# A change to a kernel

A Trainium2 kernel in raw Bass. Each change is traced through the code before it is run; then its result is given, and at the end why.

## The inputs

From the reference program:

~~~python
D_MODEL = 2048
BATCH = 1
SEQ = 256
DEPTH = 1
CHUNK = 64
RET_WIDTH = D_MODEL // 2
RET_HEADS = 8
RET_HEAD_DIM = RET_WIDTH // RET_HEADS
SSM_WIDTH = D_MODEL - RET_WIDTH
SSM_GROUP = 16
SSM_GROUPS = SSM_WIDTH // SSM_GROUP
SSM_STATE = 64
D_FF = -(-8 * D_MODEL // (3 * 256)) * 256
IN_WIDTH = 4 * RET_WIDTH + SSM_WIDTH
ROPE_BASE = 10000.0
EPS = 1e-6
kernel_name = "hybrid_retention_s5_block"
_drawn_inputs = setup_inputs
def setup_inputs(seed: int = 0) -> dict:
    key = jax.random.key(seed)
    ks = jax.random.split(key, 24)
    f32 = jnp.float32
    L = DEPTH
    def nrm(k, shape, scale):
        return jax.random.normal(k, shape, f32) * scale
    def gain(k, shape):
        return 1.0 + 0.02 * jax.random.normal(k, shape, f32)
    n = jnp.arange(SSM_STATE, dtype=f32)
    return {
        "x": nrm(ks[0], (BATCH, SEQ, D_MODEL), 1.0),
        "norm_mix_g": gain(ks[1], (L, D_MODEL)),
        "w_in": nrm(ks[2], (L, D_MODEL, IN_WIDTH), D_MODEL ** -0.5),
        "ret_gn_g": gain(ks[3], (L, RET_WIDTH)),
        "ssm_a_re": -0.5 + 0.01 * nrm(ks[4], (L, SSM_GROUPS, SSM_STATE), 1.0),
        "ssm_a_im": math.pi * n + 0.01 * nrm(ks[5], (L, SSM_GROUPS, SSM_STATE), 1.0),
        "ssm_log_dt": jax.random.uniform(ks[6], (L, SSM_GROUPS), f32, math.log(1e-3), math.log(1e-1)),
        "ssm_b_re": nrm(ks[7], (L, SSM_GROUPS, SSM_STATE, SSM_GROUP), (2 * SSM_GROUP) ** -0.5),
        "ssm_b_im": nrm(ks[8], (L, SSM_GROUPS, SSM_STATE, SSM_GROUP), (2 * SSM_GROUP) ** -0.5),
        "ssm_c_re": nrm(ks[9], (L, SSM_GROUPS, SSM_GROUP, SSM_STATE), (2 * SSM_STATE) ** -0.5),
        "ssm_c_im": nrm(ks[10], (L, SSM_GROUPS, SSM_GROUP, SSM_STATE), (2 * SSM_STATE) ** -0.5),
        "ssm_d": nrm(ks[11], (L, SSM_WIDTH), 1.0),
        "ssm_w_glu": nrm(ks[12], (L, SSM_WIDTH, SSM_WIDTH), SSM_WIDTH ** -0.5),
        "ssm_b_glu": nrm(ks[13], (L, SSM_WIDTH), 0.01),
        "ssm_out_g": gain(ks[14], (L, SSM_WIDTH)),
        "w_out": nrm(ks[15], (L, D_MODEL, D_MODEL), D_MODEL ** -0.5),
        "norm_ffn_g": gain(ks[16], (L, D_MODEL)),
        "w_gate": nrm(ks[17], (L, D_MODEL, D_FF), D_MODEL ** -0.5),
        "w_up": nrm(ks[18], (L, D_MODEL, D_FF), D_MODEL ** -0.5),
        "w_down": nrm(ks[19], (L, D_FF, D_MODEL), D_FF ** -0.5),
        "norm_final_g": gain(ks[20], (D_MODEL,)),
    }
def setup_inputs(seed=0):
    import zlib
    import numpy as np
    out = dict(_drawn_inputs(seed))
    spreads = {}
    factors = {'norm_mix_g': 2.801,
     'ret_gn_g': 54.652,
     'ssm_a_re': 200.0,
     'ssm_b_glu': 45.616,
     'ssm_out_g': 100.96,
     'norm_ffn_g': 18.974,
     'norm_final_g': 23.685,
     'ssm_a_im': 44.008,
     'ssm_log_dt': 45.848,
     'ssm_b_re': 61.48,
     'ssm_b_im': 60.192,
     'ssm_c_re': 60.696,
     'ssm_c_im': 61.384}
    for name, (base, spread) in spreads.items():
        noise = np.random.default_rng([zlib.crc32(name.encode()), seed]).standard_normal(out[name].shape)
        drawn = base * np.exp(spread * noise) if base else spread * noise
        out[name] = __import__('jax').numpy.asarray(drawn.astype(out[name].dtype))
    for name, factor in factors.items():
        out[name] = (out[name] * factor).astype(out[name].dtype)
    return out
~~~

## The kernel

This version passes the check below. Parts that the changes do not touch are left out, as marked.

~~~python
from contextlib import ExitStack
import numpy as np
import concourse.bass as bass
from concourse import mybir
P = 128
D_MODEL = 2048
SEQ = 256
TOK = SEQ // P
CHUNK = 64
HEADS = 8
HEAD_DIM = 128
RET_W = D_MODEL // 2
GROUPS, STATE, CH = 64, 64, 16
D_FF = -(-8 * D_MODEL // (3 * 256)) * 256
IN_W = 5 * RET_W
KB = D_MODEL // P
NCOL = 512
EPS = 1e-6
LOC, NCH = 8, 32
KPAD = 2 * LOC - 1
RAW = 4
SPL = 4
CK = 2 * NCOL
GRP = KB // 2
IN_COLS = [8, 9, 4, 5, 0, 2, 1, 3, 6, 7]
N_IN = len(IN_COLS) * GRP
N_GLU = 8
N_OUT = 16
GLU0 = N_IN
RET0 = GLU0 + N_GLU
SSM0 = RET0 + N_OUT
FFN0 = SSM0 + N_OUT
FG = D_FF // NCOL
LOOP0 = FFN0 + 2 * GRP
TURN = 3 * GRP
TAIL0 = LOOP0 + TURN * (FG - 1)
# ... lines 37 to 40 left out
V_MIX, V_FFN, V_BGLU, V_OUTG, V_RETG, V_SGN, V_TURN, V_COUNT = 0, 16, 32, 40, 48, 56, 58, 59
N_VEC = V_COUNT + 32
BG = 8
NB = GROUPS // BG
# ... lines 45 to 50 left out
U_TR = (12, 19)
WB_AT = (13, 15, 18, 20, 22, 24, 26, 28)
TR_AT = (15, 17, 21, 23, 25, 27, 29, 31)
V_AT = (21, 23, 25, 27, 29, 31, 33, 35)
LAST_V_AT = V_AT[-1] + 2
# ... lines 56 to 62 left out
K_AT = (33, 38, 40, 44, 49, 52, 57, 62)
Y_AT = (43, 47, 49, 53, 57, 65, 67, 71)
# ... lines 65 to 76 left out
Y1T_MM = (70, 72, 74, 76)
Y1T_OUT = (74, 76, 78, 80)
Y1T_AT = (79, 84)
GLU_ORDER = ((0, 0), (1, 0), (0, 1), (1, 1), (2, 0), (2, 1), (3, 0), (3, 1))
GLU_END = (3, 4, 6, 8)
# ... lines 82 to 87 stand in the diff
        return ctx.enter_context(nc.sbuf_tensor(name, shape, dt))
    def overlay(*layers):
        made, size = {}, 0
        for layer in layers:
            with ExitStack() as scope:
                for name, shape, dt in layer:
                    made[name] = scope.enter_context(nc.sbuf_tensor(name, shape, dt))
                size = max(size, sum(4 * int(np.prod(s[1:])) for _, s, _ in layer))
        sb("room_" + layers[0][0][0], [P, size // 4])
        return made
    def sem(name):
        return ctx.enter_context(nc.semaphore(name))
    with ctx:
        raw = sb("raw", [P, RAW, CK])
        w_hi = sb("w_hi", [P, SPL, CK], F32R)
        w_lo = sb("w_lo", [P, SPL, CK], F32R)
# ... lines 104 to 114 left out
        x2, state, swapped, kT, warm = (m[k] for k in ("x2", "state", "swapped", "kT", "warm"))
# ... lines 116 to 119 left out
        m = overlay([("u_loc", [P, GROUPS, NCH], F32)],
                    [("ffE_hi", [P, 4, SEQ], F32R), ("ffE_lo", [P, 4, SEQ], F32R)])
        u_loc, ffE_hi, ffE_lo = (m[k] for k in ("u_loc", "ffE_hi", "ffE_lo"))
        m = overlay(
            [("v", [P, TOK, RET_W], F32), ("sg", [P, TOK, RET_W], F32)],
            [("below_uT", [P, TOK, RET_W], F32), ("uT", [P, 8, SEQ], F32)],
            [("below_cosB", [P, TOK, RET_W], F32), ("cosB", [P, HALF, NCH], F32), ("sinB", [P, HALF, NCH], F32)],
            [("below_y1", [P, TOK, RET_W], F32), ("y1", [P, 2, LOC, HB, 2, CH], F32)],
            [("x_tok", [P, TOK, D_MODEL], F32)],
            [("g_final", [P, D_MODEL], F32)],
        )
# ... lines 131 to 146 stand in the diff
             ("wb0", [P, BG, LOC, CH], F32), ("below_wb1", [P, P], F32),
             ("wb1", [P, BG, LOC, CH], F32), ("wb2", [P, BG, LOC, CH], F32)],
            [("xT", [P, KB, SEQ], F32)],
            [("y1B_hi", [P, 4, SEQ], F32R), ("y1B_lo", [P, 4, SEQ], F32R), ("between", [P, 8, SEQ], F32),
             ("y1A_hi", [P, 4, SEQ], F32R), ("y1A_lo", [P, 4, SEQ], F32R)],
            [("h2B_hi", [P, 8, SEQ], F32R), ("h2B_lo", [P, 8, SEQ], F32R)],
        )
        y1A_hi, y1A_lo, y1B_hi, y1B_lo, cl, k_tab, decays, wb_t, xT, h2B_hi, h2B_lo = (
            m[k] for k in ("y1A_hi", "y1A_lo", "y1B_hi", "y1B_lo", "cl", "k_tab", "decays", "wb_t", "xT",
# ... lines 156 to 161 stand in the diff
            [("dec", [P, 2, TOK, SEQ], F32), ("sT", [P, 2, TOK, SEQ], F32)],
        )
        wbT, dec, sT = (m[k] for k in ("wbT", "dec", "sT"))
        cl_slots = [cl[:, i] for i in range(CBUF)] + [m["cl_extra"][:]]
        cl_t = sb("cl_t", [P, BG, LOC + 1, CH])
        kst = sb("kst", [P, 2, 2, KPAD * CH])
        vec = sb("vec", [P, N_VEC])
        ident = sb("ident", [P, P])
        ones = sb("ones", [P, 1])
        par = sb("par", [P, 3, GROUPS])
        dsk = sb("dsk", [P, GROUPS // 4])
# ... lines 173 to 180 left out
        ss4 = sb("ss4", [P, 2, 4, TOK])
        rstd = sb("rstd", [P, 5, TOK])
# ... lines 183 to 186 left out
        ps = ctx.enter_context(nc.psum_tensor("ps", [P, 8, NCOL], F32))
        R_MIX, R_SSM, R_FFN, R_FIN = range(4)
# ... lines 189 to 200 left out
        d_vec, d_par, d_rope, d_dsk, d_ident, d_xres, d_gfin, d_out = (sem(n) for n in (
            "d_vec", "d_par", "d_rope", "d_dsk", "d_ident", "d_xres", "d_gfin", "d_out"))
        names = (
            "high_done low_done pe_done xh_ready xl_ready proj_free dve_step pool_step angles_ready turn_step decays_ready scanned state_ready "
            "const_ready warm_ready table_ready c_ready ss_ready rstd_mix_ready rstd_ssm_ready rstd_ffn_ready rstd_fin_ready dt_ready trig_in_ready "
# ... lines 206 to 212 stand in the diff
        block = ctx.enter_context(nc.Block())
        def in_col(n):
            return IN_COLS[n // GRP]
        def chunk_source(n):
# ... lines 217 to 219 left out
            elif n < RET0:
                pair, half_ = GLU_ORDER[n - GLU0]
                return A["ssm_w_glu"][4 * P * half_:4 * P * (half_ + 1), SEQ * pair:SEQ * (pair + 1)
# ... lines 223 to 254 left out
        def _(sp):
            def load(n, src, turn=None):
                slot = n % RAW
                if turn is not None:
                    sp.wait_ge(S["low_done"], turn * TURN + (n - RAW + 1))
                elif n >= RAW:
                    sp.wait_ge(S["low_done"], n - RAW + 1)
                glu = turn is None and GLU0 <= n < RET0
                sp.dma_start((raw4 if glu else raw2)[:, slot], src).then_inc(d_raw[slot], 16)
            def load_decay(h):
                if h < 2:
                    sp.wait_ge(S["y_mm"], 3)
                else:
                    sp.wait_ge(S["sT_ready"], h - 1)
                sp.dma_start(dec[:, h % 2], A["decay"][h]).then_inc(d_dec[h % 2], 16)
            def before(n):
                if n < KB // 2:
                    sp.dma_start(xT[:, 2 * n:2 * n + 2], A["xT"][:, 2 * n:2 * n + 2]).then_inc(d_xT[n], 16)
                for t in range(TOK):
                    if n == 6 + 2 * t:
                        sp.dma_start(x_tok[:, t], A["x_tok"][:, t]).then_inc(d_xtok[t], 16)
                if n == 9:
                    sp.dma_start(ident[:], A["ident"]).then_inc(d_ident, 16)
                if n == 10:
                    sp.dma_start(b_re[:, 0:GROUPS], A["bc"][:, 0]).then_inc(d_b, 16)
                    sp.dma_start(b_im[:], A["bc"][:, 1]).then_inc(d_b, 16)
                if n == 13:
                    sp.dma_start(c_tab[:], A["bc"][:, 2:4]).then_inc(d_c, 16)
# ... lines 283 to 289 stand in the diff
                    if n == DECAY_LOAD[h]:
                        load_decay(h)
                if n == GLU0 + 9:
                    sp.wait_ge(S["y1T_mm"], 4)
                    sp.wait_ge(S["score_mm"], HEADS)
                    sp.dma_start(x2[:], A["x_tok"]).then_inc(d_xres, 16)
# ... lines 296 to 298 left out
            sp.wait_ge(S["ret_ready"], 2)
            sp.dma_start(g_final[:], A["g_final"]).then_inc(d_gfin, 16)
            with sp.Fori(0, FG - 1) as j:
                for c in range(TURN):
                    if c < 2 * GRP:
                        w = A["w_gate"] if c < GRP else A["w_up"]
                        k = 2 * (c % GRP)
                        src = w[k * P:(k + 2) * P, bass.ds((j + 1) * NCOL, NCOL)]
                    else:
                        col, k = divmod(c - 2 * GRP, 2)
                        src = A["w_down"][bass.ds(j * (4 * P) + 2 * k * P, 2 * P), col * NCOL:(col + 1) * NCOL]
                    load(LOOP0 + c, src.rearrange("(b p) n -> p b n", p=P), turn=j)
            for c in range(GRP):
                col, k = divmod(c, 2)
# ... lines 313 to 324 stand in the diff
                if turn is None:
                    act.wait_ge(d_raw[n % RAW], 16 * (n // RAW + 1))
                    if n >= SPL:
                        act.wait_ge(S["pe_done"], n - SPL + 1)
                    s = n
                else:
                    s = at
                    act.wait_ge(d_raw[s % RAW], turn * (16 * TURN // RAW) + 16 * (s // RAW + 1))
                    act.wait_ge(S["pe_done"], turn * TURN + (s - SPL + 1))
                nc.scalar.activation(w_hi[:, s % SPL], raw[:, s % RAW], ACT.Copy).then_inc(S["high_done"], 1)
# ... lines 335 to 344 left out
            nc.scalar.activation(half[:, 0:1], warm[:, 0:1], ACT.Copy).then_inc(S["table_ready"], 1)
            def ret_out(p):
                act.wait_ge(S["head_mm"], 2 * p + 2)
                nc.scalar.activation(ret[:, 2 * p:2 * p + 2].rearrange("p h s -> p (h s)"), ps[:, 7],
                                     ACT.Copy).then_inc(S["out_free"], 1)
            def turn_table(h, step):
# ... lines 351 to 354 left out
                else:
# ... lines 356 to 360 left out
                    else:
                        act.wait_ge(S["const_ready"], 1)
# ... lines 363 to 371 left out
            def side(n):
                gi, r = divmod(n - 4 - (GRP - 1), GRP)
                if n in (9, 10):
# ... lines 375 to 378 left out
                    nc.scalar.activation(ps[:, 4:8], x_tok[:, t].rearrange("p (a b) -> p a b", a=4), ACT.Square,
                                         accum_out=ss[:, R_MIX, t:t + 1]).then_inc(S["ss_ready"], 1)
                if n == 16:
                    act.wait_ge(d_c, 16)
                    for x, scale in ((0, vec[:, V_SGN + 1:V_SGN + 2]), (1, -1.0)):
                        c_flat = c_tab[:, x].rearrange("p g c -> p (g c)")
                        nc.scalar.activation(c_flat, c_flat, ACT.Copy, scale=scale).then_inc(S["c_ready"], 1)
                if n == 8:
                    act.wait_ge(S["trig_in_ready"], 1)
                    nc.scalar.activation(scr[:, 6], scr[:, 4], ACT.Sin).then_inc(S["trig_ready"], 1)
                    nc.scalar.activation(scr[:, 7], scr[:, 4], ACT.Sin, scale=0.5).then_inc(S["trig_ready"], 1)
                evac = (n - 4 - (GRP - 1)) // GRP if r == 0 and n != SG_DUE - 5 else 8 if n == SG_DUE else -1
                if 0 <= evac < len(IN_COLS):
# ... lines 392 to 396 left out
                    for t in range(TOK):
                        src = ps[:, 2 * (gi % 2) + t]
                        scale = rstd[:, R_MIX, t:t + 1]
                        half_ = (c % 2) * NCOL
# ... lines 401 to 406 left out
                        else:
                            dst, func = qs[:, t], ACT.Copy
                            if gi == 4 and t == 0:
                                act.wait_ge(S["wb_ready"], NB)
# ... lines 411 to 414 left out
                        nc.scalar.activation(dst, src, func, scale=scale).then_inc(S["proj_free"], 1)
                for h in range(2):
                    if n == U_TR[h] + 4:
                        act.wait_ge(S["uT_mm"], h + 1)
                        nc.scalar.activation(uT[:, 4 * h:4 * h + 4].rearrange("p (a b) s -> p a (b s)", a=2),
                                             ps[:, 4:6], ACT.Copy).then_inc(S["u_copied"], 1)
# ... lines 421 to 484 left out
                for h in range(2):
                    if n == Y1T_AT[h]:
                        act.wait_ge(S["y1T_ready"], 2 * h + 2)
                        act.wait_ge(S["y_mm"], NB)
# ... lines 489 to 501 left out
            def y1T_out(r):
                h, part = divmod(r, 2)
                act.wait_ge(S["y1T_mm"], r + 1)
                if r == 0:
                    act.wait_ge(S["cl_ready"], NB)
# ... lines 507 to 516 left out
            def glu_half(q):
                act.wait_ge(S["zT_ready"], q + 1)
                nc.scalar.activation(sqT[:, 4 * q:4 * q + 4], zT[:, 4 * q:4 * q + 4], ACT.Square
                                     ).then_inc(S["sqT_ready"], 1)
                for c in range(4):
                    c8 = 4 * q + c
                    nc.scalar.activation(actB_hi[:, c8], zT[:, c8], ACT.Copy,
                                         scale=vec[:, V_OUTG + c8:V_OUTG + c8 + 1]).then_inc(S["ssm_hi"], 1)
            def ret_high(q):
                for p in (2 * q, 2 * q + 1):
                    act.wait_ge(S["retT_mm"], p + 1)
                    for h in range(2):
                        nc.scalar.activation(actA_hi[:, 2 * p + h], ps[:, 4 + p, SEQ * h:SEQ * (h + 1)], ACT.Copy,
                                             scale=vec[:, V_RETG + 2 * p + h:V_RETG + 2 * p + h + 1]
                                             ).then_inc(S["ret_hi"], 1)
            def h2_high(c):
                act.wait_ge(S["h2_mm"], c + 1)
                for k in range(4):
                    kb = 4 * c + k
                    src = ps[:, 4 + 2 * (c % 2) + k // 2, SEQ * (k % 2):SEQ * (k % 2 + 1)]
                    nc.scalar.activation(h2(kb, 0), src, ACT.Copy, scale=vec[:, V_FFN + kb:V_FFN + kb + 1]
                                         ).then_inc(S["h2_hi"], 1)
            def x2_square(c):
                act.wait_ge(S["cols_added"], 5 + c)
                for t in range(TOK):
                    if c or t:
                        act.wait_ge(S["x2_sq"], 2 * c + t)
                    nc.scalar.activation(sqT[:, 0:2].rearrange("p a s -> p (a s)"),
                                         x2[:, t, NCOL * c:NCOL * (c + 1)], ACT.Square,
                                         accum_out=ss4[:, 0, c, t:t + 1]).then_inc(S["x2_sq"], 1)
# ... lines 547 to 555 left out
            def silu(chunks):
                act.wait_ge(S["pe_done"], chunks)
                for t in range(TOK):
                    nc.scalar.activation(ff_act[:, t], ps[:, t], ACT.Silu, scale=rstd[:, R_FFN, t:t + 1]
                                         ).then_inc(S["silu_ready"], 1)
# ... lines 561 to 568 left out
            def turn(j, last=False):
                for c in range(SPL, TURN + SPL):
                    high(None, turn=j, at=LOOP0 + c)
                    if c == GRP + SPL - 1:
                        ffT_high(j + 1)
                        silu(j * TURN + (LOOP0 + GRP))
                    if last and c == 2 * GRP + 8:
                        act.wait_ge(S["ffT_mm"], FG)
                        nc.scalar.activation(ffE_hi[:].rearrange("p (a b) s -> p a (b s)", a=2), ps[:, 0:2], ACT.Copy
                                             ).then_inc(S["ffT_hi_ready"], 1)
            with act.Fori(0, FG - 2) as j:
                turn(j)
# ... lines 581 to 600 stand in the diff
            def link(ins):
                steps[0] += 1
                ins.then_inc(S["dve_step"], 1)
                dve.wait_ge(S["dve_step"], steps[0])
            tt, ts, stt = nc.vector.tensor_tensor, nc.vector.tensor_scalar, nc.vector.scalar_tensor_tensor
            def low(n, turn=None, at=None):
                if turn is None:
                    dve.wait_ge(S["high_done"], n + 1)
                    s = n
                else:
                    s = at
                    dve.wait_ge(S["high_done"], turn * TURN + (s + 1))
                tt(w_lo[:, s % SPL], raw[:, s % RAW], w_hi[:, s % SPL].bitcast(F32), ALU.subtract
                   ).then_inc(S["low_done"], 1)
# ... lines 615 to 631 left out
            def angles():
# ... lines 633 to 640 left out
                ts(scr[:, 4], scr[:, 10], -3.1415925, 3.1415925, ALU.max, ALU.min).then_inc(S["trig_in_ready"], 1)
# ... lines 642 to 676 left out
            def s5_powers(done):
# ... lines 678 to 691 left out
                nc.vector.memset(b_re[:, GROUPS], 0.0).then_inc(S["b_pad_ready"], 1)
# ... lines 693 to 812 left out
            def y1_low(q):
                dve.wait_ge(S["y1T_hi_ready"], q + 1)
                hi, lo = y1T_parts[q]
                tt(lo[:], y1T[:, 4 * q:4 * q + 4], hi[:].bitcast(F32), ALU.subtract).then_inc(S["y1T_lo_ready"], 1)
            def glu_half(q):
                dve.wait_ge(S["sig_ready"], 4 * q + 4)
                at = slice(4 * q, 4 * q + 4)
                tt(zT[:, at], zT[:, at], y1T[:, at], ALU.mult).then_inc(S["zT_ready"], 1)
                dve.wait_ge(S["ssm_hi"], 4 * q + 4)
                dve.wait_ge(S["zT_ready"], q + 1)
                for c in range(4 * q, 4 * q + 4):
                    gain_low(actB_lo[:, c], zT[:, c], V_OUTG + c, actB_hi[:, c]).then_inc(S["ssm_lo"], 1)
            def ret_low(q):
                for p in (2 * q, 2 * q + 1):
                    dve.wait_ge(S["ret_hi"], 2 * p + 2)
                    for h in range(2):
                        gain_low(actA_lo[:, 2 * p + h], ps[:, 4 + p, SEQ * h:SEQ * (h + 1)], V_RETG + 2 * p + h,
                                 actA_hi[:, 2 * p + h]).then_inc(S["ret_lo"], 1)
            def h2_low(c):
                for k in range(4):
                    kb = 4 * c + k
                    if k % 2 == 0:
                        dve.wait_ge(S["h2_hi"], kb + 2)
                    src = ps[:, 4 + 2 * (c % 2) + k // 2, SEQ * (k % 2):SEQ * (k % 2 + 1)]
                    gain_low(h2(kb, 1), src, V_FFN + kb, h2(kb, 0)).then_inc(S["h2_lo"], 1)
            def out_col_ret(c):
                if c == 0:
                    dve.wait_ge(d_xres, 16)
                dve.wait_ge(S["pe_done"], RET0 + 4 * (c + 1))
                cols = x2[:, :, NCOL * c:NCOL * (c + 1)]
                b0 = 2 * (c % 2)
                tt(cols, ps[:, b0:b0 + 2], cols, ALU.add).then_inc(S["cols_added"], 1)
            def out_col_ssm(c):
# ... lines 846 to 848 left out
                dve.wait_ge(S["cols_added"], c + 1)
# ... lines 850 to 852 left out
                last.then_inc(S["cols_added"], 1)
            def ff(count, chunks):
                dve.wait_ge(S["pe_done"], chunks)
                dve.wait_ge(S["silu_ready"], count * 2)
                for t in range(TOK):
                    last = stt(ff_act[:, t], ps[:, 2 + t], rstd[:, R_FFN, t:t + 1], ff_act[:, t], ALU.mult, ALU.mult)
                last.then_inc(S["ff_ready"], 1)
# ... lines 860 to 864 left out
            def down_col(chunks, before, c):
                dve.wait_ge(S["pe_done"], chunks)
                dve.wait_ge(S["cols_added"], before)
                b0 = 6 - 2 * (c % 2)
                cols = x2[:, :, NCOL * c:NCOL * (c + 1)]
                tt(cols, ps[:, b0:b0 + 2], cols, ALU.add).then_inc(S["cols_added"], 1)
            def side(n):
# ... lines 872 to 890 left out
                for b in range(NB):
# ... lines 892 to 895 left out
                    if n == K_AT[b] + 4:
                        dve.wait_ge(S["kpsum_free"], b + 1)
                        diag = kst_w[:, b % 2, :, LOC - 1]
                        tt(diag, diag, dtmp[:, 2 * b:2 * b + 2], ALU.add).then_inc(S["kst_ready"], 1)
# ... lines 900 to 908 left out
                for q in range(2):
                    if n == Y1T_AT[q]:
                        y1_low(q)
                    if n == NORM_AT[q]:
                        normalise(q)
                    if n == GLU0 + GLU_END[2 * q + 1] + 3:
# ... lines 915 to 921 stand in the diff
                if r == 0 and 0 <= c < 4:
                    out_col_ret(c)
                if r == 0 and 4 <= c < 8:
                    out_col_ssm(c - 4)
                c, r = divmod(n - (SSM0 + 9), 4)
# ... lines 927 to 930 left out
            for n in range(LOOP0 + SPL):
# ... lines 932 to 939 left out
            def turn(j, last=False):
                for c in range(SPL, TURN + SPL):
# ... lines 942 to 946 left out
                    if last and c == 2 * GRP + 8:
                        dve.wait_ge(S["ffT_hi_ready"], FG)
                        tt(ffE_lo[:].rearrange("p (a b) s -> p a (b s)", a=2), ps[:, 0:2],
                           ffE_hi[:].rearrange("p (a b) s -> p a (b s)", a=2).bitcast(F32), ALU.subtract
                           ).then_inc(S["ffT_lo_ready"], 1)
                    if c >= 2 * GRP + 5 and c % 2:
                        col = (c - 2 * GRP - 5) // 2
                        down_col(j * TURN + (LOOP0 + 2 * GRP + 2 * col + 2), j * 4 + (col + 5), col)
# ... lines 955 to 992 stand in the diff
            def link(ins):
                steps[0] += 1
                ins.then_inc(S["pool_step"], 1)
                pool.wait_ge(S["pool_step"], steps[0])
            tt, ts = nc.gpsimd.tensor_tensor, nc.gpsimd.tensor_scalar
            def rsqrt(dst, src, ready, width=TOK):
                tt(dst, src, half[:, 0:width], ALU.pow).then_inc(ready, 1)
            pool.wait_ge(S["table_ready"], 1)
            nc.gpsimd.memset(half[:], -0.5)
            nc.gpsimd.memset(ones[:], 1.0)
            nc.gpsimd.memset(decays[:, :, 0], 0.0)
            nc.gpsimd.memset(kst_w[:, 0, :, 0:LOC - 1], 0.0)
            nc.gpsimd.memset(kst_w[:, 1, :, 0:LOC - 1], 0.0).then_inc(S["const_ready"], 1)
# ... lines 1006 to 1017 left out
            def u_local(h):
                pool.wait_ge(S["u_copied"], h + 1)
# ... lines 1020 to 1035 left out
            def load_k(b):
                pool.wait_ge(d_kst[b % 2], 16 * (b // 2 + 1))
                if b == 0:
                    pool.wait_ge(S["wb_mm"], NB)
# ... lines 1040 to 1058 left out
            for q in range(2):
                if q == 0:
                    for b in range(6, NB):
# ... lines 1062 to 1064 left out
                at = slice(8 * q, 8 * q + 8)
                link(ts(rv[:, at], mv[:, at, 1], 1.0, EPS, ALU.mult, ALU.add))
                rsqrt(rret[:, at], rv[:, at], S["rret_ready"], 8)
            pool.wait_ge(S["ssq_ready"], 1)
            rsqrt(rstd[:, R_SSM], ss[:, R_SSM], S["rstd_ssm_ready"])
            for c in range(1, 4):
                pool.wait_ge(S["x2_sq"], 2 * c + 2)
# ... lines 1072 to 1083 stand in the diff
        @block.tensor
        def _(pe):
            mm, tr = nc.tensor.matmul, nc.tensor.transpose
            def three(o, x_hi, x_lo, h, l, first, last):
                mm(o, x_hi, h, start=first, stop=False)
                mm(o, x_hi, l, start=False, stop=False)
                return mm(o, x_lo, h, start=False, stop=last)
            def column_chunk(n, s, blocks, banks, first, last):
                for k in range(2):
                    at = slice(NCOL * k, NCOL * (k + 1))
                    hi, lo = blocks[k]
                    for t in range(TOK):
                        tok = slice(P * t, P * (t + 1))
                        ins = three(ps[:, banks + t], hi[:, tok], lo[:, tok], w_hi[:, s, at], w_lo[:, s, at],
# ... lines 1098 to 1105 stand in the diff
                return [(act_block(kb + k, 0), act_block(kb + k, 1)) for k in range(2)]
            def h2_pair(kb):
                return [(h2(kb + k, 0), h2(kb + k, 1)) for k in range(2)]
            def ff_pair(hi, lo, kb):
                return [(hi[:, kb + k], lo[:, kb + k]) for k in range(2)]
            def u_transposes(h):
# ... lines 1112 to 1114 left out
                    pe.wait_ge(d_ident, 16)
                else:
                    pe.wait_ge(S["wbT_ready"], sum(t < U_TR[1] for t in TR_AT))
                for blk in range(4 * h, 4 * h + 4):
                    for t in range(TOK):
# ... lines 1120 to 1137 stand in the diff
                    pe.wait_ge(S["b_pad_ready"], 1)
                    pe.wait_ge(S["wbT_ready"], NB)
                else:
                    pe.wait_ge(S["kpsum_free"], b)
                if K_BANK[b] == 6:
                    pe.wait_ge(S["v_free"], 2 * NB)
                for g in range(BG):
                    h, q = divmod(g, 4)
                    gg = BG * b + g
                    ins = mm(ps[32 * q:32 * q + 32, K_BANK[b], P * h:P * (h + 1)],
# ... lines 1148 to 1150 left out
            def inputs_back(b):
                pe.wait_ge(S["vt_ready"], 2 * b + 2)
                if b:
                    pe.wait_ge(S["v_free"], 2 * b)
                for x in range(2):
                    for a in range(2):
                        ins = tr(ps[:, 6, P * (2 * x + a):P * (2 * x + a + 1)], vt[:, a, STATE * x:STATE * x + P],
                                 ident[:])
                ins.then_inc(S["vT_mm"], 1)
            def chunk_inputs(b):
                pe.wait_ge(S["wbT_ready"], b + 1)
                if b % HB == 0:
                    pe.wait_ge(d_u[b // HB], 16 * LOC)
# ... lines 1164 to 1207 left out
            def y_batch(b):
                pe.wait_ge(S["state_ready"], b // HB + 1)
                pe.wait_ge(d_ktab[b % TBUF], 16 * LOC * (b // TBUF + 1))
                if b:
                    pe.wait_ge(S["y1_ready"], b)
                else:
                    pe.wait_ge(S["vt_ready"], 2 * NB)
                if Y_BANK[b] == 6:
                    pe.wait_ge(S["kpsum_free"], NB)
# ... lines 1217 to 1226 left out
            def y1_transposes(r):
                h, part = divmod(r, 2)
# ... lines 1229 to 1237 left out
            def ret_transposes(q):
# ... lines 1239 to 1243 left out
                    pe.wait_ge(S["sT_ready"], 8)
                for p in (2 * q, 2 * q + 1):
                    for h in range(2):
                        for t in range(TOK):
# ... lines 1248 to 1263 stand in the diff
                    pe.wait_ge(S["h2_lo"], 4 * (c - 1))
                elif c == 0:
                    pe.wait_ge(S["ssq_ready"], 1)
                for k in range(4):
                    for t in range(TOK):
                        at = (k % 2) * SEQ + t * P
                        col = P * (4 * c + k)
                        ins = tr(ps[:, 4 + 2 * (c % 2) + k // 2, at:at + P], x2[:, t, col:col + P], ident[:])
                ins.then_inc(S["h2_mm"], 1)
            def ff_transposes(count, bank=4):
                pe.wait_ge(S["ff_ready"], count)
                for k in range(4):
                    for t in range(TOK):
# ... lines 1277 to 1297 stand in the diff
                for i in range(4):
                    if n == QK_TR[i]:
                        qk_transposes(i)
                for h in range(HEADS):
                    if n == HEAD_AT[h]:
                        head(h)
                    if n == SCORE_AT[h]:
                        score(h)
                for r in range(4):
                    if n == Y1T_MM[r]:
                        y1_transposes(r)
                for q in range(2):
                    if n == RET_TR[q]:
                        ret_transposes(q)
                c, r = divmod(n - (SSM0 + 5), 4)
                if r == 0 and 0 <= c < 4:
                    h2_transposes(c)
# ... lines 1315 to 1326 left out
            for n in range(GLU0, RET0):
                pair, half_ = GLU_ORDER[n - GLU0]
# ... lines 1329 to 1333 left out
                pe.wait_ge(S["y1T_lo_ready"], 1 + half_)
# ... lines 1335 to 1346 left out
            for n in range(RET0, FFN0):
                idx, i = divmod(n - RET0, 4)
                c, part = idx % 4, idx // 4
                if i == 0 and idx >= 2:
                    pe.wait_ge(S["cols_added"], idx - 1)
                if part == 0 and i == 0 and c < 2:
                    pe.wait_ge(S["sig_ready"], 6 + 2 * c)
                if part == 0 and c == 0:
                    pe.wait_ge(S["ret_lo"], 2 * i + 2)
                if part == 1 and c == 0 and i == 0:
                    pe.wait_ge(S["ssm_lo"], 8)
# ... lines 1358 to 1360 left out
            for n in range(FFN0, LOOP0):
                up, i = divmod(n - FFN0, GRP)
                if n == FFN0:
                    pe.wait_ge(S["cols_added"], 7)
                if n == FFN0 + GRP:
                    pe.wait_ge(S["cols_added"], 8)
                if not up and i % 2 == 0:
                    pe.wait_ge(S["h2_lo"], 2 * i + 4)
# ... lines 1369 to 1371 left out
            def turn(j, final=False):
                for c in range(TURN):
                    part, i = divmod(c, GRP)
                    if c == 0:
                        pe.wait_ge(S["silu_ready"], (j + 1) * 2)
                    if c == GRP:
                        pe.wait_ge(S["ff_ready"], j + 1)
# ... lines 1379 to 1383 left out
                    else:
                        col, k = divmod(i, 2)
                        if k == 0 and col >= 2:
                            pe.wait_ge(S["cols_added"], j * 4 + (7 + col))
                        column_chunk(None, c % SPL, ff_pair(ffT_hi, ffT_lo, 2 * k), 6 - 2 * (col % 2), k == 0, k == 1)
                    if final and c == 2 * GRP + 4:
                        ff_transposes(FG, 0)
                    if c == GRP - 1:
                        pe.wait_ge(S["cols_added"], j * 4 + 8)
                        ff_transposes(j + 1)
# ... lines 1394 to 1417 stand in the diff
    return (LOC * np.arange(NCH)[None, :] + np.arange(LOC)[:, None]).reshape(-1)
def _constants():
    time = _time_order()
    f32 = np.float32
# ... lines 1422 to 1479 left out
~~~

## The check

Each version is built for the chip and then run in the instruction-level simulator with its race detector on. The run must end, and the outputs must be finite and agree with the reference within bounds. A version can fail by a data race, a semaphore race, a deadlock, NaN or inf, wrong values, a read of memory that it has not written, or a refusal by the build. The simulator fills memory that was never written with NaN and refuses most reads of bytes that still belong to an earlier tile.

## Change 1, to the kernel above

~~~diff
--- before.py
+++ after.py
@@ -82,6 +82,11 @@
 SIDE_FIRST = (GLU0 + 3, GLU0 + 4)
 SIDE_FIRST_LOW = (GLU0 + 4,)
 WARM = 4
+SQUARES_AT = 8
+LAST_ORDER = ((0, 0), (0, 1), (1, 0), (1, 1), (2, 0), (3, 0), (2, 1), (3, 1))
+LAST_BANK = {2: 6, 3: 0}
+OUT_PARTS = ((0, slice(0, 1024)), (0, slice(1024, 2048)),
+             (1, slice(0, 512)), (1, slice(512, 1024)), (1, slice(1024, 1536)))
 def build(nc, A, out):
     ctx = ExitStack()
     def sb(name, shape, dt=F32):
@@ -131,16 +136,6 @@
         v, sg, uT, x_tok, g_final = (m[k] for k in ("v", "sg", "uT", "x_tok", "g_final"))
         cos, sin, y1 = (cosA, m["cosB"]), (sinA, m["sinB"]), m["y1"]
         m = overlay(
-            [("b_im", [P, GROUPS, CH], F32), ("above_b_im", [P, 2, GROUPS, CH], F32), ("b_re", [P, GROUPS + 1, CH], F32),
-             ("c", [P, 2, GROUPS, CH], F32), ("pr", [P, LOC + 1, GROUPS], F32), ("pi", [P, LOC + 1, GROUPS], F32)],
-            [("qs", [P, TOK, NCOL], F32), ("qr", [P, TOK, NCOL], F32), ("rot", [P, TOK, NCOL], F32)],
-            [("zT", [P, 8, SEQ], F32), ("sqT", [P, 8, SEQ], F32), ("y1T", [P, 8, SEQ], F32)],
-            [("x_gain", [P, TOK, D_MODEL], F32)],
-        )
-        b_im, b_re, c_tab, pr, pi = (m[k] for k in ("b_im", "b_re", "c", "pr", "pi"))
-        qs, qr, rot, zT, sqT, y1T, x_gain = (m[k] for k in ("qs", "qr", "rot", "zT", "sqT", "y1T", "x_gain"))
-        sb("to_128", [P, 16])
-        m = overlay(
             [("cl", [P, CBUF, BG, LOC + 1, CH], F32), ("k_tab", [P, TBUF, BG, P], F32),
              ("decays", [P, HALF, NCH], F32)],
             [("below_wb_t", [P, BG, LOC + 1, CH], F32), ("wb_t", [P, BG, LOC, CH], F32), ("above_wb_t", [P, P], F32),
@@ -156,6 +151,16 @@
                            "h2B_hi", "h2B_lo"))
         wb = [m[k] for k in ("wb0", "wb1", "wb2")]
         y1T_parts = ((y1A_hi, y1A_lo), (y1B_hi, y1B_lo))
+        m = overlay(
+            [("b_im", [P, GROUPS, CH], F32), ("above_b_im", [P, 2, GROUPS, CH], F32), ("b_re", [P, GROUPS + 1, CH], F32),
+             ("c", [P, 2, GROUPS, CH], F32), ("pr", [P, LOC + 1, GROUPS], F32), ("pi", [P, LOC + 1, GROUPS], F32)],
+            [("qs", [P, TOK, NCOL], F32), ("qr", [P, TOK, NCOL], F32), ("rot", [P, TOK, NCOL], F32)],
+            [("zT", [P, 8, SEQ], F32), ("sqT", [P, 8, SEQ], F32), ("y1T", [P, 8, SEQ], F32)],
+            [("x_gain", [P, TOK, D_MODEL], F32)],
+        )
+        b_im, b_re, c_tab, pr, pi = (m[k] for k in ("b_im", "b_re", "c", "pr", "pi"))
+        qs, qr, rot, zT, sqT, y1T, x_gain = (m[k] for k in ("qs", "qr", "rot", "zT", "sqT", "y1T", "x_gain"))
+        sb("to_128", [P, 16])
         m = overlay(
             [("wbT", [P, 2, BG, P], F32)],
             [("cl_extra", [P, BG, LOC + 1, CH], F32)],
@@ -206,7 +211,7 @@
             "trig_ready pow_ready uT_mm u_copied cl_ready wb_ready wb0_ready wb_mm k_mm wbT_ready "
             "kpsum_free kst_ready r8_ready b_pad_ready v_mm v_free qr_ready qk_mm qk_free score_mm sT_ready head_mm out_free "
             "bn_ready rret_ready ret_ready retT_mm ret_hi ret_lo y_mm y1_ready zero_ready vt_ready vT_mm y1T_mm y1T_ready y1T_hi_ready y1T_lo_ready sig_ready "
-            "zT_ready sqT_ready ssm_hi ssm_lo ssq_mm ssq_ready cols_added last_added h2_mm h2_hi h2_lo x2_sq silu_ready ff_ready "
+            "zT_ready sqT_ready ssm_hi ssm_lo sq_added ssq_mm ssq_ready cols_added last_added h2_mm h2_hi h2_lo x2_sq silu_ready ff_ready "
             "ffT_mm ffT_hi_ready ffT_lo_ready fin_sq gain_done fin_ready fin1_ready last_mm"
         ).split()
         S = {n: sem(n) for n in names}
@@ -283,7 +288,7 @@
                 if n == 14:
                     sp.dma_start(dsk[:], A["dsk"]).then_inc(d_dsk, 16)
                     sp.dma_start(eye16[:], A["eye16"]).then_inc(d_dsk, 16)
-                if n == LAST_V_AT + 4:
+                if n == LAST_V_AT + 6:
                     sp.wait_ge(S["vT_mm"], NB)
                     sp.dma_start(rope[:], A["rope"]).then_inc(d_rope, 16)
                 for h in range(HEADS):
@@ -313,12 +318,10 @@
                 row = (FG - 1) * 4 * P + 2 * k * P
                 load(TAIL0 + c, A["w_down"][row:row + 2 * P, col * NCOL:(col + 1) * NCOL]
                      .rearrange("(b p) n -> p b n", p=P))
-            for i in range(3):
-                t, h = divmod(i, 2)
+            for i, (t, at) in enumerate(OUT_PARTS):
                 sp.wait_ge(S["fin_ready"], i + 1)
-                sp.dma_start(out[:, t, 1024 * h:1024 * (h + 1)], x_gain[:, t, 1024 * h:1024 * (h + 1)]
-                             ).then_inc(d_out, 16)
-            sp.wait_ge(d_out, 64)
+                sp.dma_start(out[:, t, at], x_gain[:, t, at]).then_inc(d_out, 16)
+            sp.wait_ge(d_out, 16 * (len(OUT_PARTS) + 1))
         @block.scalar
         def _(act):
             def high(n, turn=None, at=None):
@@ -581,20 +584,20 @@
             turn(FG - 2, last=True)
             for c in range(SPL, GRP):
                 high(TAIL0 + c)
-            for c in range(4):
-                for t in range(TOK):
-                    act.wait_ge(S["last_added"], 2 * c + t + 1)
-                    if c or t:
-                        act.wait_ge(S["fin_sq"], 2 * c + t)
-                    nc.scalar.activation(y1T[:, 0:2].rearrange("p a s -> p (a s)"),
-                                         x2[:, t, NCOL * c:NCOL * (c + 1)], ACT.Square,
-                                         accum_out=ss4[:, 1, c, t:t + 1]).then_inc(S["fin_sq"], 1)
-            act.wait_ge(S["gain_done"], 5)
+            for i, (c, t) in enumerate(LAST_ORDER):
+                act.wait_ge(S["last_added"], i + 1)
+                if i:
+                    act.wait_ge(S["fin_sq"], i)
+                nc.scalar.activation(y1T[:, 0:2].rearrange("p a s -> p (a s)"),
+                                     x2[:, t, NCOL * c:NCOL * (c + 1)], ACT.Square,
+                                     accum_out=ss4[:, 1, c, t:t + 1]).then_inc(S["fin_sq"], 1)
+            act.wait_ge(S["gain_done"], 6)
             act.wait_ge(S["rstd_fin_ready"], 2)
-            nc.scalar.activation(x_gain[:, 1, 1024:2048], x_gain[:, 1, 1024:2048], ACT.Copy, scale=rstd[:, R_FIN, 1:2]
+            at = slice(NCOL * 3, NCOL * 4)
+            nc.scalar.activation(x_gain[:, 1, at], x_gain[:, 1, at], ACT.Copy, scale=rstd[:, R_FIN, 1:2]
                                  ).then_inc(S["fin1_ready"], 1)
             act.wait_ge(S["fin1_ready"], 1)
-            act.dma_start(out[:, 1, 1024:2048], x_gain[:, 1, 1024:2048]).then_inc(d_out, 16)
+            act.dma_start(out[:, 1, at], x_gain[:, 1, at]).then_inc(d_out, 16)
         @block.vector
         def _(dve):
             steps = [0]
@@ -915,7 +918,13 @@
                         glu_half(q)
                     if n == RET_TR[q] + 4:
                         ret_low(q)
-                if n == RET0 + 10:
+                if n == RET0 + SQUARES_AT:
+                    dve.wait_ge(S["sqT_ready"], 2)
+                    for k in (4, 2):
+                        if k < 4:
+                            dve.wait_ge(S["sq_added"], 1)
+                        tt(sqT[:, 0:k], sqT[:, 0:k], sqT[:, k:2 * k], ALU.add).then_inc(S["sq_added"], 1)
+                if n == RET0 + SQUARES_AT + 5:
                     dve.wait_ge(S["ssq_mm"], 1)
                     ts(ss[:, R_SSM], ps[:, 4, 0:TOK], 1 / RET_W, EPS, ALU.mult, ALU.add).then_inc(S["ssq_ready"], 1)
                 c, r = divmod(n - (RET0 + 7), 4)
@@ -955,38 +964,49 @@
             with dve.Fori(0, FG - 2) as j:
                 turn(j)
             turn(FG - 2, last=True)
-            def finish_col(col):
+            def add_col(col):
                 at = slice(NCOL * col, NCOL * (col + 1))
                 dve.wait_ge(S["pe_done"], TAIL0 + 2 * col + 2)
                 dve.wait_ge(S["cols_added"], 4 * (FG - 1) + col + 5)
                 for t in range(TOK):
                     tt(x2[:, t, at], ps[:, 6 - 2 * (col % 2) + t], x2[:, t, at], ALU.add
                        ).then_inc(S["last_added"], 1)
+            def gain_col(col):
+                at = slice(NCOL * col, NCOL * (col + 1))
                 dve.wait_ge(S["last_added"], 2 * col + 2)
                 tt(x_gain[:, :, at], x2[:, :, at], g_final[:, at].unsqueeze(1).to_broadcast([P, TOK, NCOL]),
                    ALU.mult).then_inc(S["gain_done"], 1)
+            def finish_part(i):
+                col, t = LAST_ORDER[i]
+                at = slice(NCOL * col, NCOL * (col + 1))
+                dve.wait_ge(S["last_mm"], i - 3)
+                if i == 4:
+                    dve.wait_ge(S["cols_added"], 4 * FG + 4)
+                tt(x2[:, t, at], ps[:, LAST_BANK[col] + t], x2[:, t, at], ALU.add).then_inc(S["last_added"], 1)
+                dve.wait_ge(S["last_added"], i + 1)
+                tt(x_gain[:, t, at], x2[:, t, at], g_final[:, at], ALU.mult).then_inc(S["gain_done"], 1)
+            def scale_parts(which):
+                dve.wait_ge(S["gain_done"], 4 + 2 * which)
+                dve.wait_ge(S["rstd_fin_ready"], which + 1)
+                for t, at in OUT_PARTS:
+                    if t == which:
+                        ts(x_gain[:, t, at], x_gain[:, t, at], rstd[:, R_FIN, t:t + 1], None, ALU.mult
+                           ).then_inc(S["fin_ready"], 1)
             dve.wait_ge(d_gfin, 16)
-            for c in range(SPL, GRP):
-                low(TAIL0 + c)
-                if c % 2:
-                    finish_col((c - 5) // 2)
-            finish_col(2)
-            at = slice(NCOL * 3, NCOL * 4)
-            for t in range(TOK):
-                dve.wait_ge(S["last_mm"], t + 1)
-                if t == 0:
-                    dve.wait_ge(S["cols_added"], 4 * FG + 4)
-                tt(x2[:, t, at], ps[:, 4 + t], x2[:, t, at], ALU.add).then_inc(S["last_added"], 1)
-                dve.wait_ge(S["last_added"], 7 + t)
-                tt(x_gain[:, t, at], x2[:, t, at], g_final[:, at], ALU.mult).then_inc(S["gain_done"], 1)
-            for i in range(3):
-                t, h = divmod(i, 2)
-                at = slice(1024 * h, 1024 * (h + 1))
-                if h == 0:
-                    dve.wait_ge(S["gain_done"], 4 + t)
-                    dve.wait_ge(S["rstd_fin_ready"], t + 1)
-                ts(x_gain[:, t, at], x_gain[:, t, at], rstd[:, R_FIN, t:t + 1], None, ALU.mult
-                   ).then_inc(S["fin_ready"], 1)
+            low(TAIL0 + 4)
+            low(TAIL0 + 5)
+            add_col(0)
+            gain_col(0)
+            low(TAIL0 + 6)
+            add_col(1)
+            low(TAIL0 + 7)
+            gain_col(1)
+            finish_part(4)
+            finish_part(5)
+            scale_parts(0)
+            finish_part(6)
+            finish_part(7)
+            scale_parts(1)
         @block.gpsimd
         def _(pool):
             steps = [0]
@@ -1072,12 +1092,13 @@
                 link(tt(ss4[:, 0, 0], ss4[:, 0, 0], ss4[:, 0, c], ALU.add))
             link(ts(ss[:, R_FFN], ss4[:, 0, 0], 1 / D_MODEL, EPS, ALU.mult, ALU.add))
             rsqrt(rstd[:, R_FFN], ss[:, R_FFN], S["rstd_ffn_ready"])
-            for c in range(1, 3):
-                pool.wait_ge(S["fin_sq"], 2 * c + 2)
-                link(tt(ss4[:, 1, 0], ss4[:, 1, 0], ss4[:, 1, c], ALU.add))
+            pool.wait_ge(S["fin_sq"], 4)
+            link(tt(ss4[:, 1, 0], ss4[:, 1, 0], ss4[:, 1, 1], ALU.add))
             for t in range(TOK):
-                pool.wait_ge(S["fin_sq"], 7 + t)
                 one = slice(t, t + 1)
+                pool.wait_ge(S["fin_sq"], 5 + 2 * t)
+                link(tt(ss4[:, 1, 0, one], ss4[:, 1, 0, one], ss4[:, 1, 2, one], ALU.add))
+                pool.wait_ge(S["fin_sq"], 6 + 2 * t)
                 link(tt(ss[:, R_FIN, one], ss4[:, 1, 0, one], ss4[:, 1, 3, one], ALU.add))
                 link(ts(ss[:, R_FIN, one], ss[:, R_FIN, one], 1 / D_MODEL, EPS, ALU.mult, ALU.add))
                 rsqrt(rstd[:, R_FIN, one], ss[:, R_FIN, one], S["rstd_fin_ready"], 1)
@@ -1098,8 +1119,6 @@
                                     first and k == 0, last and k == 1)
                         if 2 * k + t == 3:
                             ins.then_inc(S["pe_done"], 1)
-                        if n is not None:
-                            beside(n, 2 * k + t)
             def ready(n, turn=None):
                 pe.wait_ge(S["low_done"], n + 1 if turn is None else turn * TURN + (n + 1))
             def act_pair(kb):
@@ -1120,18 +1139,16 @@
                         at = (blk % 2) * SEQ + t * P
                         ins = tr(ps[:, 4 + blk // 2 % 2, at:at + P], u_tok[:, t, P * blk:P * (blk + 1)], ident[:])
                 ins.then_inc(S["uT_mm"], 1)
-            def wb_transposes(b, part):
-                if part == 1:
-                    pe.wait_ge(S["wb_ready"], b + 1)
-                    pe.wait_ge(S["wb0_ready"], b + 1)
-                    pe.wait_ge(S["u_copied"], 1 if TR_AT[b] < U_TR[1] else 2)
-                    if b:
-                        pe.wait_ge(S["wbT_ready"], b)
-                for g in range(4 * (part - 1), 4 * part):
+            def wb_transposes(b):
+                pe.wait_ge(S["wb_ready"], b + 1)
+                pe.wait_ge(S["wb0_ready"], b + 1)
+                pe.wait_ge(S["u_copied"], 1 if TR_AT[b] < U_TR[1] else 2)
+                if b:
+                    pe.wait_ge(S["wbT_ready"], b)
+                for g in range(BG):
                     ins = tr(ps[:, 4 + g // 4, P * (g % 4):P * (g % 4 + 1)],
                              wb[b % 3][:, g].rearrange("p d c -> p (d c)"), ident[:])
-                if part == 2:
-                    ins.then_inc(S["wb_mm"], 1)
+                ins.then_inc(S["wb_mm"], 1)
             def k_tables(b):
                 pe.wait_ge(S["cl_ready"], b + 1)
                 if b == 0:
@@ -1248,16 +1265,14 @@
                             at = SEQ * h + P * t
                             ins = tr(ps[:, 4 + p, at:at + P], ret[:, 2 * p + h, P * t:P * (t + 1)], ident[:])
                     ins.then_inc(S["retT_mm"], 1)
-            def channel_squares(part):
-                if part == 0:
-                    pe.wait_ge(S["const_ready"], 1)
-                    pe.wait_ge(S["sqT_ready"], 2)
-                    pe.wait_ge(S["ret_lo"], 4)
-                t, half_ = divmod(part, 2)
-                for k in range(4 * half_, 4 * half_ + 4):
-                    ins = mm(ps[:, 4, t:t + 1], sqT[:, k, P * t:P * (t + 1)], ones[:], start=(k == 0), stop=(k == 7))
-                if part == 3:
-                    ins.then_inc(S["ssq_mm"], 1)
+            def channel_squares():
+                pe.wait_ge(S["const_ready"], 1)
+                pe.wait_ge(S["sq_added"], 2)
+                pe.wait_ge(S["ret_lo"], 4)
+                for t in range(TOK):
+                    for k in range(2):
+                        ins = mm(ps[:, 4, t:t + 1], sqT[:, k, P * t:P * (t + 1)], ones[:], start=(k == 0), stop=(k == 1))
+                ins.then_inc(S["ssq_mm"], 1)
             def h2_transposes(c):
                 pe.wait_ge(S["cols_added"], 5 + c)
                 if c >= 2:
@@ -1277,21 +1292,21 @@
                         at = (k % 2) * SEQ + t * P
                         ins = tr(ps[:, bank + k // 2, at:at + P], ff_act[:, t, P * k:P * (k + 1)], ident[:])
                 ins.then_inc(S["ffT_mm"], 1)
-            def beside(n, part):
+            def side(n):
                 for b in range(NB):
-                    if n == TR_AT[b] and part in (1, 2):
-                        wb_transposes(b, part)
-                    if n == V_AT[b] and part == 0:
+                    if n == V_AT[b]:
                         chunk_inputs(b)
-                    if n == K_AT[b] and part == 0:
+                if n == LAST_V_AT:
+                    inputs_back(NB - 1)
+                for b in range(NB):
+                    if n == TR_AT[b]:
+                        wb_transposes(b)
+                    if n == K_AT[b]:
                         k_tables(b)
-                    if n == Y_AT[b] and part == 0:
+                    if n == Y_AT[b]:
                         y_batch(b)
-                if n == LAST_V_AT and part == 0:
-                    inputs_back(NB - 1)
-                if n == RET0 + 6:
-                    channel_squares(part)
-            def side(n):
+                if n == RET0 + SQUARES_AT:
+                    channel_squares()
                 for h in range(2):
                     if n == U_TR[h]:
                         u_transposes(h)
@@ -1394,24 +1409,25 @@
             with pe.Fori(0, FG - 2) as j:
                 turn(j)
             turn(FG - 2, final=True)
-            for i in range(GRP - 2):
+            for i in range(GRP // 2):
                 col, k = divmod(i, 2)
-                if k == 0 and col >= 2:
-                    pe.wait_ge(S["last_added"], 2 * (col - 1))
-                elif k == 0:
+                if k == 0:
                     pe.wait_ge(S["cols_added"], 4 * (FG - 1) + 7 + col)
                 if i == 0:
                     pe.wait_ge(S["ffT_lo_ready"], FG)
                 ready(TAIL0 + i)
                 column_chunk(None, i % SPL, ff_pair(ffE_hi, ffE_lo, 2 * k), 6 - 2 * (col % 2), k == 0, k == 1)
-            pe.wait_ge(S["last_added"], 4)
-            ready(TAIL0 + GRP - 1)
-            for t in range(TOK):
+            for i, (col, t) in enumerate(LAST_ORDER[4:]):
                 tok = slice(P * t, P * (t + 1))
+                if i == 0:
+                    pe.wait_ge(S["last_added"], 2)
                 for k in range(4):
-                    s, at = (GRP - 2 + k // 2) % SPL, slice(NCOL * (k % 2), NCOL * (k % 2 + 1))
-                    ins = three(ps[:, 4 + t], ffE_hi[:, k, tok], ffE_lo[:, k, tok], w_hi[:, s, at], w_lo[:, s, at],
-                                k == 0, k == 3)
+                    n = TAIL0 + 2 * col + k // 2
+                    if t == 0 and k % 2 == 0:
+                        ready(n)
+                    at = slice(NCOL * (k % 2), NCOL * (k % 2 + 1))
+                    ins = three(ps[:, LAST_BANK[col] + t], ffE_hi[:, k, tok], ffE_lo[:, k, tok],
+                                w_hi[:, n % SPL, at], w_lo[:, n % SPL, at], k == 0, k == 3)
                 ins.then_inc(S["last_mm"], 1)
 SSM_ORDER = np.arange(RET_W).reshape(2, 8, 4, CH).transpose(0, 2, 1, 3).reshape(-1)
 def _time_order():
~~~

### Trace

1. The diff in its order:
   - New constants: `SQUARES_AT`, `LAST_ORDER`, `LAST_BANK`, `OUT_PARTS`.
   - The `b_im`/`qs`/`zT`/`x_gain` room and its `to_128` pad move behind the `cl` room.
   - New semaphore `sq_added`.
   - The `rope` load moves from n=41 to n=43.
   - SP stores five parts; the final `d_out` wait is 96.
   - ACT squares follow `LAST_ORDER`; ACT scales only columns 1536:2048 of t=1.
   - DVE folds `sqT` 8→4→2 at RET0+8; the read of bank 4 moves to RET0+13.
   - The DVE tail is rewritten around `last_added`, `gain_done`, `fin_ready`.
   - Pool final sums use new `fin_sq` counts.
   - PE: `beside` is dissolved into `side`, `wb_transposes` is one piece, `channel_squares` has 4 matmuls, and tail columns 2 and 3 use banks 6,7 and 0,1.

2. Room move. The largest layer is 1024+2048+1040+2048+576+576 = 7312 words; with 16 words of pad it is 7328 words, 29312 bytes, exactly 229×128. Neither room changes size, so only base addresses change. Is some `m` taken from the wrong dict? `wb = [m[k] ...]` still stands before the reassignment; `m["cl_extra"]` is read after the overlay that has `cl_extra`. All names are bound before the engine blocks. Both rooms keep their inner offsets. This closes.

3. `rope`. SP at n=43 waits `vT_mm` 8. The last `inputs_back(7)` is in PE's `side(37)`. Could PE need load 43 to get there? Loads through 42 are issued before that wait, and PE at 37 needs none later than about 38. The first q columns, gi=4, leave PSUM at n = 43 (4+7+32), so the table is not wanted before the q data. The consumer's wait is left out, but SP's load 42 needs only `low_done` 39, which DVE passes before it can stand at 43.

4. `side` against `beside`. The order at one n was V/K/Y in order of b, then TR; now it is V, the last `inputs_back`, then TR, K, Y. Collisions:
   - n=21..31: V then TR, as before.
   - n=33: K(0) came before V(6); now V(6) precedes K(0).
   - n=49: Y(2) then K(4), kept by the b loop.
   - n=57: Y(4) then K(6), kept.
   - n=37 holds only the last `inputs_back`.

   Does V(6) before K(0) close a cycle? `chunk_inputs(6)` waits `wbT_ready` 7, whose TR(6) was at 29. The waits inside it are partly left out; the printed `inputs_back` waits, `vt_ready` and `v_free`, concern V work issued before n=33. `k_tables(0)` waits `wbT_ready` 8, from TR(7) at 31. Neither printed wait needs the other's result.

5. `pe_done(n)` now may rise before the side work of n, where earlier it followed it. Does a reader use `pe_done` as proof of that work? The printed consumers use own counters: `uT_mm`, `vT_mm`, `wb_mm` (in `load_k`), `y_mm` (in `load_decay` and at `Y1T_AT`), `kpsum_free`. `high` uses `pe_done` only for the `w_hi` slots, which the side work does not read. Some evacuation waits are left out and cannot be settled here.

6. Merged `wb_transposes(b)`: the same waits stand before the first transpose, g runs 0..7 over banks 4 and 5, and one increment follows the last. TR(0) at 15 and TR(1) at 17 need `u_copied` 1; `u_transposes(1)` at 19 needs `wbT_ready` 2. The Trainium skill's PSUM page says matmuls start and complete in program order, so the last increment covers all eight.

7. Squares. DVE at n=96 waits `sqT_ready` 2. Can it block? DVE's `glu_half(1)` ran at n = 80+8+3 = 91 and there waited `ssm_hi` 8, which ACT issues after its `sqT_ready` increments. So the wait is met. First add: 0:4 += 4:8, `sq_added` 1; wait 1; second: 0:2 += 2:4, `sq_added` 2. That wait is needed and is present. PE waits `sq_added` 2, then sums k=0,1 for each t with start at 0 and stop at 1. All eight blocks are in the sum.

8. Does PE at side(96) hold DVE back from side(96)? DVE needs `high_done` 97, ACT needs `pe_done` 93, and PE has at least 96. `ret_lo` 4 comes from `RET_TR[0] + 4`; that constant is left out, but PE demanded the same count two chunks earlier. A `ret_low(1)` that precedes n=96 on DVE would need `RET_TR[1]` ≤ RET0+4, already run by PE. DVE then waits `ssq_mm` at 101, after PE's 96.

9. Bank 4 around it: `ret_lo` 4 means p=0 (bank 4) and p=1 are read. The t=1 start clears bits of the bank, but t=0 is finished and its data stay. `h2_transposes(0)` at SSM0+5 = 109 waits `ssq_ready`, issued at 101. ACT's reuse of `sqT[:, 0:2]` in `x2_square(0)` waits `cols_added` 5, a DVE increment after DVE's `ssq_mm` wait.

10. Tail numbers: FG = 5632/512 = 11, LOOP0 = 136, TAIL0 = 376, a multiple of 4. PE i=0..3 runs slots 0..3 into banks 6,7 then 4,5, after `cols_added` 47 and 48. The last turn's columns 2 and 3 bring exactly 47 and 48, so both bank pairs are free.

11. PE last parts: (2,0) bank 6, (3,0) bank 0, (2,1) bank 7, (3,1) bank 1. Chunks are 380,381 for column 2 and 382,383 for column 3, slots 0,1 and 2,3. `ready` runs for t=0 only, and both t=1 parts come after their t=0 part. Banks 6,7: PE waits `last_added` 2, both adds of column 0. Are banks 0,1 still being read by the `ffE` copies? PE waited `ffT_lo_ready` FG at i=0, and DVE's subtraction had waited `ffT_hi_ready` FG. Both readers are done.

12. Slots: ACT high(380..383) waits `pe_done` 377..380; PE reaches 380 with four chunks. DVE order: low 380, low 381, `add_col(0)` (`pe_done` 378), `gain_col(0)`, low 382, `add_col(1)` (380), low 383. PE needs only `last_added` 2 and these lows. No cycle appears.

13. `add_col(1)` reads 4,5 while PE may write 6 or 0. `finish_part(4)` waits `last_mm` 1 and reads bank 6; part 5 waits 2, bank 0; part 6 waits 3, bank 7; part 7 waits 4, bank 1. PE never returns to a bank already being read. `cols_added` 4·11+4 = 48 is reached.

14. Counts. `last_added` runs 1..8 in `LAST_ORDER`, matching ACT's i+1. `fin_sq` 4 means columns 0,1; 5 is (2,0), 6 is (3,0), 7 is (2,1), 8 is (3,1), matching Pool's 5+2t and 6+2t. Every dependent Pool step goes through `link`. `gain_done`: 1, 2, then 3, 4 (t=0 complete), 5, 6 (t=1 complete). `scale_parts(0)` waits 4, `scale_parts(1)` and ACT wait 6.

15. Does `scale_parts(0)`, placed before part 6, deadlock? It needs `rstd_fin_ready` 1 ← `fin_sq` 6 ← `last_added` 6, issued by part 5. No.

16. Stores: `fin_ready` 1..5 follows `OUT_PARTS` order, two of t=0 and three of t=1. ACT writes and stores 1536:2048 of t=1, disjoint from DVE's. `d_out` is 6·16 = 96, waited only in full. `x_gain` occupies words 0..4095 and the ACT scratch `y1T` 4096..6143, so they are disjoint. New operands are fp32 (F32R in PE's tail matmuls and in `low`), at most one PSUM tensor per DVE instruction, and Pool touches only SBUF.

17. Weighing: no printed line gives a fault. The riskiest new access is PE's write of banks 0,1 for column 3, closed by `pe.wait_ge(S["ffT_lo_ready"], FG)`, with the in-place fold of `sqT` next, closed by the two `sq_added` waits. What remains open is the left-out evacuation and chunk-input code behind steps 4 and 5. The forecast is a pass.

Verdict before the run: it passes the check (chance of passing: 85 in 100).

### Result

The version passed the check. It also gave the right result on a Trainium2 chip.

## Why change 1 passed

A near version failed with a data race:

~~~text
PsumBankConflict: PSUM bank conflict (core 0): PE WRITE(ps) and the earlier Activation READ(ps) both use PSUM bank 4, partitions 0-31, and nothing orders them: the earlier instruction is Activation instruction #62 and engine PE is only synchronized with Activation instructions through #58.
Prior Instruction I-693 : ACT Activation wait:S[uT_mm]>=2 out=[dt.float32@uT_set+1024:[[2048, 128], [1, 1024]]] in=[dt.float32@ps_set+2048:[[4096, 128], [1, 1024]], 0, 1, 0] func=ActivationFunctionType.Copy  update:S[u_copied]++1
[cut]
~~~

From that version to this one:

~~~diff
--- before.py
+++ after.py
@@ -1143,8 +1143,7 @@
                 pe.wait_ge(S["wb_ready"], b + 1)
                 pe.wait_ge(S["wb0_ready"], b + 1)
+                pe.wait_ge(S["u_copied"], 1 if TR_AT[b] < U_TR[1] else 2)
                 if b:
                     pe.wait_ge(S["wbT_ready"], b)
-                else:
-                    pe.wait_ge(S["u_copied"], 1)
                 for g in range(BG):
                     ins = tr(ps[:, 4 + g // 4, P * (g % 4):P * (g % 4 + 1)],
~~~

The place most easily broken is the merged `wb_transposes(b)`. It writes PSUM banks 4 and 5, which `u_transposes(h)` also fills and ACT copies out through `ps[:, 4:6]`. With `U_TR = (12, 19)` and `TR_AT = (15, 17, 21, ...)`, b=0 and b=1 follow only the first copy. From b=2 (n=21) the second `u_transposes` has already run, so the second copy must finish too. `pe.wait_ge(S["u_copied"], 1 if TR_AT[b] < U_TR[1] else 2)` demands exactly that.

The near version waited only `u_copied` 1, and only for b=0. Its message names the ACT read of bank 4 that waits `S[uT_mm]>=2` and covers 1024 elements, banks 4 and 5. PE was synchronized with ACT only through #58, while the read is #62. The PE writer is not identified; likely it is `wb_transposes(2)`. Its `wbT_ready` wait did not order that copy.

The stronger wait closes no cycle. ACT makes the second copy at n=23, needing `pe_done` 20 and `uT_mm` 2, both from PE work before its side work at 21.

The deciding rule is in the message and in the Trainium skill's PSUM page: two engines on one bank and quadrant must be ordered. The chip run of the passing version was right; the near version on a chip is not run.

The trace in hindsight. The forecast was right. Steps 4 to 16 decided it together. Step 6 quoted the deciding wait only as "need `u_copied` 1" for b=0 and b=1; it never tried b=2 at n=21, where the value is 2, nor whether that wait could block.

Step 5 is false in "where earlier it followed it": `beside(n, 3)` stood after the increment at `2 * k + t == 3`, so `channel_squares(3)` was issued after `pe_done`.

Steps 3, 4, 5 and 8 rested partly on left-out lines: the `rope` consumer, the evacuation and chunk-input waits, and `RET_TR`. The pass settles those doubts for the simulator, and the chip run gave the right result.

To carry over. When pieces of transpose work that share PSUM banks with another engine's copy are merged or moved, check for each batch number, not only the first, that the wait count covers the latest copy out of those banks.
